# A change to a kernel

A Trainium2 kernel in Tile. Each change is traced through the code before it is run; then its result is given, and at the end why.

## The inputs

From the reference program:

~~~python
D_MODEL = 2048
BATCH = 1
SEQ = 256
DEPTH = 1
N_MIXERS = 3
N_HEADS = 16
HEAD_DIM = D_MODEL // N_HEADS
D_FF = 4 * D_MODEL
CONV_WIDTH = 31
MOBA_BLOCK = 256
MOBA_TOPK = 3
MOBA_Q_CHUNK = 16
FOX_Q_BLOCK = 128
NORM_EPS = 1e-6
NEG_INF = -1e30
LAYER_MIXERS = tuple(i % N_MIXERS for i in range(DEPTH))
N_CONV = LAYER_MIXERS.count(0)
N_MOBA = LAYER_MIXERS.count(1)
N_FOX = LAYER_MIXERS.count(2)
HEAD_DIM_2 = 128
N_HEADS_A = D_MODEL // 256
N_KV_A = max(1, N_HEADS_A // 4)
N_HEADS_B = D_MODEL // 256
GRID_W = 64
NA_ROWS = 8
NA_COLS = 16
Q_BLOCK = 128
ROPE_THETA = 10000.0
ROPE_AXIS_DIM = HEAD_DIM_2 // 2
D_FF_2 = -(-(8 * D_MODEL) // (3 * 256)) * 256
IN_SPLITS = (
    N_HEADS_A * HEAD_DIM_2,
    N_KV_A * HEAD_DIM_2,
    N_KV_A * HEAD_DIM_2,
    N_HEADS_B * HEAD_DIM_2,
    N_HEADS_B * HEAD_DIM_2,
    N_HEADS_B * HEAD_DIM_2,
    D_MODEL,
    D_MODEL,
)
D_IN = sum(IN_SPLITS)
_drawn_inputs = setup_inputs
def setup_inputs(seed=0):
    out = dict(first_inputs(seed))
    for name, value in second_inputs(seed + 1).items():
        if name != "x":
            out[name + "_2"] = value
    return out
def setup_inputs(seed=0):
    import zlib
    import numpy as np
    out = dict(_drawn_inputs(seed))
    spreads = {}
    factors = {'norm1_g': 4.596,
     'norm2_g': 3.33,
     'conv_b_in': 4.764,
     'conv_ln_g': 4.229,
     'conv_ln_b': 4.739,
     'conv_b_out': 2.927,
     'b_ada_2': 5.749,
     'norm1_w_2': 8.0,
     'q_norm_w_2': 8.0,
     'k_norm_w_2': 8.0,
     'nat_rpb_2': 51.242,
     'norm2_w_2': 6.909,
     'conv_dw_b': 3.667}
    for name, (base, spread) in spreads.items():
        noise = np.random.default_rng([zlib.crc32(name.encode()), seed]).standard_normal(out[name].shape)
        drawn = base * np.exp(spread * noise) if base else spread * noise
        out[name] = jnp.asarray(drawn.astype(out[name].dtype))
    for name, factor in factors.items():
        out[name] = (out[name] * factor).astype(out[name].dtype)
    return out
~~~

## The kernel

This version passes the check below.

~~~python
import math
from contextlib import ExitStack
import numpy as np
import concourse.bass as bass
import concourse.tile as tile
from concourse import mybir
F32 = mybir.dt.float32
F32R = mybir.dt.float32r
AF = mybir.ActivationFunctionType
ALU = mybir.AluOpType
AX = mybir.AxisListType
P = 128
D = 2048
KB = D // P
S = 256
HD = 128
GRID_W = 64
NA_ROWS = 8
NA_COLS = 16
CONV_W = 31
D_FF = 8192
D_FF2 = 5632
EPS = 1e-6
SCALE = HD ** -0.5
FF_GROUPS = (16, 14, 14)
_VEC = [
    ("c", 16), ("c_2", 16), ("norm1_g", 16), ("norm2_g", 16), ("mod_b", 96),
    ("conv_b_in", 32), ("conv_dw_b", 16), ("conv_ln_g", 16), ("conv_ln_b", 16),
    ("conv_b_out", 16), ("norm1_w_2", 16), ("norm2_w_2", 16), ("b_ada_2", 96),
    ("final_w_2", 16), ("q_norm_w_2", 1), ("k_norm_w_2", 1), ("conv_dw_w", 16 * CONV_W),
]
VOFF = {}
_o = 0
for _n, _w in _VEC:
    VOFF[_n] = _o
    _o += _w
NVEC = _o
C_COS, C_SIN, C_ROT, C_FLIP, C_ID, C_MASK, NCONST = 0, 256, 512, 640, 768, 896, 960
class Builder:
    def __init__(self, ctx, tc, a):
        self.tc, self.nc, self.a = tc, tc.nc, a
        pool = lambda n, b, **k: ctx.enter_context(tc.tile_pool(name=n, bufs=b, **k))
        self.big = pool("big", 1)
        self.wp = pool("wp", 4)
        self.sp = pool("sp", 4)
        self.tp = pool("tp", 8)
        self.ps = pool("ps", 5, space=bass.MemoryType.PSUM)
        self.n = 0
        self.jobs = []
    def nm(self, s):
        self.n += 1
        return f"{s}_{self.n}"
    def t1(self, w=S):
        return self.tp.tile([P, w], F32, tag="t1", name=self.nm("t1"))
    def t2(self):
        return self.tp.tile([P, 2, S], F32, tag="t2", bufs=2, name=self.nm("t2"))
    def small(self, w=16):
        return self.tp.tile([P, w], F32, tag="sm", bufs=4, name=self.nm("sm"))
    def keep(self, shape, name):
        return self.big.tile(shape, F32, tag=name, name=name)
    def mmps(self):
        return self.ps.tile([P, 2 * S], F32, tag="mm", name=self.nm("mm"))
    def aux(self):
        return self.ps.tile([P, 2 * S], F32, tag="aux", bufs=3, name=self.nm("aux"))
    def vec(self, name, i=0, n=1):
        o = VOFF[name] + i
        return self.vecs[:, o:o + n]
    def split(self, hi, lo, src):
        self.nc.scalar.copy(hi, src)
        self.nc.vector.tensor_tensor(out=lo, in0=src, in1=hi, op=ALU.subtract)
    def load_w(self, src, nk=16):
        w = self.wp.tile([P, nk, P], F32, tag="wf", name=self.nm("wf"))
        self.nc.sync.dma_start(out=w, in_=src.rearrange("p (k c) -> p k c", c=P))
        parts = []
        for k0 in range(0, nk, 8):
            n = min(8, nk - k0)
            wh = self.sp.tile([P, n, P], F32R, tag="wh", name=self.nm("wh"))
            wl = self.sp.tile([P, n, P], F32R, tag="wl", name=self.nm("wl"))
            self.split(wh, wl, w[:, k0:k0 + n, :])
            parts.append((wh, wl))
        return parts
    def mm(self, ps, w, k, x, first, last):
        wh, wl = w[k // 8]
        h, l = wh[:, k % 8, :], wl[:, k % 8, :]
        full = x.rearrange("p a t -> p (a t)")
        def main():
            self.nc.tensor.matmul(ps, lhsT=h, rhs=full, start=first, stop=last, skip_group_check=True)
        def corr():
            self.nc.tensor.matmul(ps[:, :S], lhsT=l, rhs=x[:, 0, :], start=False, stop=False, skip_group_check=True)
        if last:
            corr()
            main()
        else:
            main()
            corr()
    def mm_group(self, ws, x, ks, xs=None):
        xs = xs or ks
        pss = [self.mmps() for _ in ws]
        for i, (k, kx) in enumerate(zip(ks, xs)):
            for ps, w in zip(pss, ws):
                self.mm(ps, w, k, x[:, kx], i == 0, i == len(ks) - 1)
        return pss
    def linear(self, srcs, x, nk, evict, step=None, lead=3):
        j = 0
        while j < len(srcs):
            g = lead if j == 0 else 1
            g = min(g, len(srcs) - j)
            ws = [self.load_w(srcs[j + i], nk) for i in range(g)]
            pss = self.mm_group(ws, x, list(range(nk)))
            for i in range(g):
                evict(j + i, pss[i])
                if step:
                    step()
            j += g
    def total(self, ps, bias=None, scale=1.0):
        nc = self.nc
        tb, s = self.t1(), self.t1()
        if bias is None:
            nc.scalar.copy(tb, ps[:, S:])
        else:
            nc.scalar.activation(tb, ps[:, S:], AF.Identity, bias=bias)
        nc.vector.tensor_tensor(out=s, in0=ps[:, :S], in1=tb, op=ALU.add)
        return s
    def mod_part(self, src, part, cvec, bias, out):
        nc = self.nc
        acc = self.wp.tile([P, D], F32, tag="acc", bufs=1, name=self.nm("acc"))
        for k in range(KB):
            w = self.wp.tile([P, D], F32, tag="wf", name=self.nm("wm"))
            nc.sync.dma_start(out=w, in_=src[k * P:(k + 1) * P, part * D:(part + 1) * D])
            if k == 0:
                nc.vector.tensor_scalar_mul(acc, w, cvec[:, k:k + 1])
            else:
                nc.vector.scalar_tensor_tensor(out=acc, in0=w, scalar=cvec[:, k:k + 1], in1=acc,
                                               op0=ALU.mult, op1=ALU.add)
            yield
        red = self.small()
        for g in range(4):
            tr = self.aux()
            for j in range(4):
                nc.tensor.transpose(tr[:, j * P:(j + 1) * P], acc[:, (4 * g + j) * P:(4 * g + j + 1) * P], self.ident)
            nc.vector.tensor_reduce(out=red[:, 4 * g:4 * g + 4], in_=tr.rearrange("p (j k) -> p j k", k=P),
                                    op=ALU.add, axis=AX.X)
        nc.vector.tensor_add(out=out, in0=red, in1=bias)
        yield
    def run(self, gen):
        for _ in gen:
            pass
    def step(self, n=1):
        for _ in range(n):
            while self.jobs:
                try:
                    next(self.jobs[0])
                    break
                except StopIteration:
                    self.jobs.pop(0)
    def flush(self):
        while self.jobs:
            self.step()
    def rsqrt(self, v):
        nc = self.nc
        y, t = self.t1(), self.t1()
        nc.scalar.activation(y, v, AF.Ln)
        nc.scalar.activation(y, y, AF.Exp, scale=-0.5)
        nc.vector.tensor_tensor(out=t, in0=y, in1=y, op=ALU.mult)
        nc.vector.scalar_tensor_tensor(out=t, in0=t, scalar=-0.5, in1=v, op0=ALU.mult, op1=ALU.mult)
        r = self.t1()
        nc.vector.scalar_tensor_tensor(out=r, in0=t, scalar=1.5, in1=y, op0=ALU.add, op1=ALU.mult)
        return r
    def rstd(self, ps):
        v = self.t1()
        self.nc.vector.tensor_scalar_add(v, ps, EPS)
        return self.rsqrt(v)
    def sq_into(self, ps, src, first, last, ones=None):
        sq = self.t1()
        self.nc.scalar.activation(sq, src, AF.Square)
        self.nc.tensor.matmul(ps, lhsT=self.ones_d if ones is None else ones, rhs=sq, start=first, stop=last)
    def norm_to(self, dst, ps, a, b):
        nc = self.nc
        r = self.rstd(ps)
        for kb in range(KB):
            h = self.t1()
            nc.vector.tensor_tensor(out=h, in0=self.x[:, kb], in1=r, op=ALU.mult)
            h2 = self.t1()
            nc.scalar.activation(h2, h, AF.Identity, scale=a[:, kb:kb + 1], bias=b[:, kb:kb + 1])
            self.split(dst[:, kb, 0], dst[:, kb, 1], h2)
    def gain(self, name, sc, g):
        t = self.keep([P, 16], name)
        self.nc.vector.scalar_tensor_tensor(out=t, in0=sc, scalar=1.0, in1=g, op0=ALU.add, op1=ALU.mult)
        return t
    def actHL(self, tag):
        return self.big.tile([P, KB, 2, S], F32R, tag=tag, name=self.nm(tag))
    def head_norm_rope(self, q, w, out):
        nc = self.nc
        ps = self.aux()
        self.sq_into(ps[:, :S], q, True, True, ones=self.ones_h)
        r = self.rstd(ps[:, :S])
        qn = self.t1()
        nc.vector.scalar_tensor_tensor(out=qn, in0=q, scalar=w, in1=r, op0=ALU.mult, op1=ALU.mult)
        rot = self.aux()
        nc.tensor.matmul(rot[:, :S], lhsT=self.rot, rhs=qn, start=True, stop=True)
        ta, tb = self.t1(), self.t1()
        nc.vector.tensor_tensor(out=ta, in0=qn, in1=self.cos, op=ALU.mult)
        nc.vector.tensor_tensor(out=tb, in0=rot[:, :S], in1=self.sin, op=ALU.mult)
        nc.vector.tensor_tensor(out=out, in0=ta, in1=tb, op=ALU.add)
    def tokens_first(self, v, out):
        nc = self.nc
        tr = self.aux()
        for kb in range(2):
            nc.tensor.transpose(tr[:, kb * P:(kb + 1) * P], v[:, kb * P:(kb + 1) * P], self.ident)
        nc.scalar.copy(out, tr[:, :S])
    def attend(self, q, k, v, dst, bias=None):
        nc = self.nc
        sc = self.aux()
        for b in range(2):
            nc.tensor.matmul(sc[:, b * S:(b + 1) * S], lhsT=q[:, b * P:(b + 1) * P], rhs=k,
                             start=(b == 0), stop=(b == 1), skip_group_check=True)
        p = self.t2()
        m, l = self.small(2), self.small(2)
        if bias is None:
            src = sc.rearrange("p (b k) -> p b k", b=2)
            scale = SCALE
        else:
            src = p
            scale = 1.0
            for b in range(2):
                nc.vector.scalar_tensor_tensor(out=p[:, b], in0=sc[:, b * S:(b + 1) * S], scalar=SCALE, in1=bias[b],
                                               op0=ALU.mult, op1=ALU.add)
        nc.vector.tensor_reduce(out=m, in_=src, op=ALU.max, axis=AX.X)
        nc.vector.tensor_scalar_mul(m, m, -scale)
        for b in range(2):
            nc.scalar.activation(p[:, b], src[:, b], AF.Exp, scale=scale, bias=m[:, b:b + 1],
                                 accum_out=l[:, b:b + 1])
        nc.vector.reciprocal(l, l)
        for b in range(2):
            nc.vector.tensor_scalar_mul(p[:, b], p[:, b], l[:, b:b + 1])
        tr = self.aux()
        for kb in range(2):
            for b in range(2):
                nc.tensor.transpose(tr[:, kb * S + b * P:kb * S + (b + 1) * P], p[:, b, kb * P:(kb + 1) * P], self.ident)
        pt = self.t2()
        nc.scalar.copy(pt.rearrange("p a t -> p (a t)"), tr)
        o = self.aux()
        for kb in range(2):
            nc.tensor.matmul(o[:, :S], lhsT=v[:, kb * P:(kb + 1) * P], rhs=pt[:, kb], start=(kb == 0), stop=(kb == 1))
        self.split(dst[:, 0], dst[:, 1], o[:, :S])
    def build(self):
        nc, a = self.nc, self.a
        vecs = self.vecs = self.keep([P, NVEC], "vecs")
        nc.sync.dma_start(out=vecs, in_=a["vecs"])
        const = self.keep([P, NCONST], "const")
        nc.sync.dma_start(out=const, in_=a["const"])
        self.cos, self.sin = const[:, C_COS:C_COS + S], const[:, C_SIN:C_SIN + S]
        self.rot, self.flip = const[:, C_ROT:C_ROT + P], const[:, C_FLIP:C_FLIP + P]
        self.ident = const[:, C_ID:C_ID + P]
        mask = const[:, C_MASK:C_MASK + GRID_W]
        self.ones_d = self.keep([P, P], "ones_d")
        nc.vector.memset(self.ones_d, 1.0 / D)
        self.ones_h = self.keep([P, P], "ones_h")
        nc.vector.memset(self.ones_h, 1.0 / HD)
        x = self.x = self.keep([P, KB, S], "x")
        nc.sync.dma_start(out=x, in_=a["xT"].rearrange("p (k t) -> p k t", t=S))
        sc = self.keep([P, 32], "silu_c")
        nc.scalar.activation(sc, vecs[:, 0:32], AF.Silu)
        mods = self.keep([P, 192], "mods")
        mod = lambda b, i: mods[:, b * 96 + i * 16:b * 96 + (i + 1) * 16]
        def mod_job(b, i):
            return self.mod_part(a["mod_w"] if b == 0 else a["w_ada"], i, sc[:, b * 16:(b + 1) * 16],
                                 self.vec("mod_b" if b == 0 else "b_ada_2", i * 16, 16), mod(b, i))
        SH1, SC1, G1, SH2, SC2, G2 = range(6)
        st = self.aux()
        for kb in range(KB):
            self.sq_into(st[:, :S], x[:, kb], kb == 0, kb == KB - 1)
        self.run(mod_job(0, SC1))
        self.run(mod_job(0, SH1))
        a1 = self.gain("a1", mod(0, SC1), self.vec("norm1_g", 0, 16))
        h = self.actHL("hHL")
        self.norm_to(h, st[:, :S], a1, mod(0, SH1))
        self.jobs = [mod_job(0, SC2), mod_job(0, SH2), mod_job(0, G1)]
        co = self.big.tile([P, KB, S], F32, tag="m", name="co")
        half = {}
        mean = self.aux()
        def conv_block(i, u):
            dst = co[:, i]
            w = lambda j: self.vec("conv_dw_w", i * CONV_W + j)
            nc.vector.tensor_scalar(out=dst, in0=u, scalar1=w(CONV_W - 1), scalar2=self.vec("conv_dw_b", i),
                                    op0=ALU.mult, op1=ALU.add)
            for j in range(CONV_W - 2, -1, -1):
                s = CONV_W - 1 - j
                nc.vector.scalar_tensor_tensor(out=dst[:, s:], in0=u[:, :S - s], scalar=w(j), in1=dst[:, s:],
                                               op0=ALU.mult, op1=ALU.add)
            nc.tensor.matmul(mean[:, :S], lhsT=self.ones_d, rhs=dst, start=(i == 0), stop=(i == KB - 1))
        def ev_in(j, ps):
            i, gate = j // 2, j % 2
            s = self.total(ps, bias=self.vec("conv_b_in", i + 16 * gate))
            if not gate:
                half[i] = s
            else:
                sg = self.t1()
                nc.scalar.activation(sg, s, AF.Sigmoid)
                u = self.tp.tile([P, S], F32, tag="u", bufs=2, name=self.nm("u"))
                nc.vector.tensor_tensor(out=u, in0=half.pop(i), in1=sg, op=ALU.mult)
                conv_block(i, u)
        self.linear([a["conv_in"][(j // 2) + 16 * (j % 2)] for j in range(32)], h, KB, ev_in,
                    step=lambda: self.step(2))
        self.flush()
        mu = self.t1()
        nc.scalar.copy(mu, mean[:, :S])
        var = self.aux()
        for kb in range(KB):
            nc.vector.tensor_tensor(out=co[:, kb], in0=co[:, kb], in1=mu, op=ALU.subtract)
            self.sq_into(var[:, :S], co[:, kb], kb == 0, kb == KB - 1)
        r = self.rstd(var[:, :S])
        s = self.actHL("uHL")
        for kb in range(KB):
            nc.vector.tensor_tensor(out=co[:, kb], in0=co[:, kb], in1=r, op=ALU.mult)
            t = self.t1()
            nc.scalar.activation(t, co[:, kb], AF.Silu, scale=self.vec("conv_ln_g", kb),
                                 bias=self.vec("conv_ln_b", kb))
            self.split(s[:, kb, 0], s[:, kb, 1], t)
        def residual(j, ps, g, bias=None, stat=None):
            t = self.total(ps, bias)
            nc.vector.scalar_tensor_tensor(out=x[:, j], in0=t, scalar=g[:, j:j + 1], in1=x[:, j],
                                           op0=ALU.mult, op1=ALU.add)
            if stat is not None:
                self.sq_into(stat, x[:, j], j == 0, j == KB - 1)
        g1 = self.keep([P, 16], "g1")
        nc.vector.tensor_scalar_add(g1, mod(0, G1), 1.0)
        st = self.aux()
        self.linear([a["conv_out"][j] for j in range(16)], s, KB,
                    lambda j, ps: residual(j, ps, g1, self.vec("conv_b_out", j), st[:, :S]))
        a2 = self.gain("a2", mod(0, SC2), self.vec("norm2_g", 0, 16))
        h = self.actHL("hHL")
        self.norm_to(h, st[:, :S], a2, mod(0, SH2))
        self.jobs = [mod_job(0, G2)] + [mod_job(1, i) for i in (SC1, SH1, G1, SC2, SH2, G2)]
        g2 = self.keep([P, 16], "g2")
        st = self.aux()
        for g in range(4):
            u = self.actHL("uHL")
            def ev_up(j, ps, u=u):
                t, r, v = self.total(ps), self.t1(), self.t1()
                nc.scalar.activation(r, t, AF.Relu)
                nc.vector.tensor_tensor(out=v, in0=r, in1=r, op=ALU.mult)
                self.split(u[:, j, 0], u[:, j, 1], v)
            self.linear([a["w1"][g * 16 + j] for j in range(16)], h, KB, ev_up, step=lambda: self.step(1),
                        lead=3 if g == 0 else 1)
            if g == 0:
                self.step(1)
                nc.vector.tensor_scalar_add(g2, mod(0, G2), 1.0)
            last = g == 3
            self.linear([a["w2"][j][:, g * D:(g + 1) * D] for j in range(16)], u, KB,
                        lambda j, ps, last=last: residual(j, ps, g2, None, st[:, :S] if last else None),
                        step=lambda: self.step(1), lead=1)
        self.flush()
        a3 = self.gain("a3", mod(1, SC1), self.vec("norm1_w_2", 0, 16))
        h = self.actHL("hHL")
        self.norm_to(h, st[:, :S], a3, mod(1, SH1))
        att = self.big.tile([P, 8 * 6 * GRID_W + 4 * S], F32, tag="m", name="att")
        bias = att[:, :8 * 6 * GRID_W].rearrange("p (h i c) -> p h i c", h=8, i=6)
        kv = att[:, 8 * 6 * GRID_W:].rearrange("p (n t) -> p n t", n=4)
        rpb = a["rpb"]
        for hh in range(8):
            raw = self.t2()
            raw = raw.rearrange("p a t -> p (a t)")[:, :6 * GRID_W]
            for rl in range(2):
                src = bass.AP(tensor=rpb.tensor, offset=(hh * 15 + 5 - rl) * 127, ap=[[1, 64], [127, 6], [1, 64]])
                nc.sync.dma_start(out=raw[rl * 64:(rl + 1) * 64].rearrange("p (i c) -> p i c", i=6), in_=src)
            ps = self.aux()
            nc.tensor.matmul(ps[:, :6 * GRID_W], lhsT=self.flip, rhs=raw, start=True, stop=True)
            nc.vector.tensor_tensor(out=bias[:, hh], in0=ps[:, :6 * GRID_W].rearrange("p (i c) -> p i c", i=6),
                                    in1=mask.unsqueeze(1).to_broadcast([P, 6, GRID_W]), op=ALU.add)
        y = self.actHL("uHL")
        order = [8, 9, 10, 11] + list(range(8))
        for i in range(8):
            order += [12 + i, 20 + i, 28 + i]
        tmp = {}
        def ev_qkv(j, ps):
            blk = order[j]
            t = self.total(ps)
            if blk in (8, 9):
                self.head_norm_rope(t, self.vec("k_norm_w_2"), kv[:, blk - 8])
            elif blk in (10, 11):
                self.tokens_first(t, kv[:, blk - 8])
            elif blk < 8:
                q = self.t1()
                self.head_norm_rope(t, self.vec("q_norm_w_2"), q)
                self.attend(q, kv[:, blk // 4], kv[:, 2 + blk // 4], y[:, blk])
            elif blk < 28:
                tmp[blk] = t
            else:
                i = blk - 28
                v = self.t1()
                self.tokens_first(t, v)
                bb = bias[:, i].rearrange("p i c -> p (i c)")
                self.attend(tmp.pop(12 + i), tmp.pop(20 + i), v, y[:, 8 + i],
                            bias=(bb[:, 2 * GRID_W:6 * GRID_W], bb[:, :4 * GRID_W]))
        self.linear([a["win"][b] for b in order], h, KB, ev_qkv)
        m = self.actHL("m")
        for j in range(16):
            ga = self.mm_group([self.load_w(a["win"][36 + j])], h, list(range(16)))[0]
            sa, sb = self.t1(), self.t1()
            nc.scalar.activation(sa, self.total(ga), AF.Sigmoid)
            gb = self.mm_group([self.load_w(a["win"][52 + j])], h, list(range(16)))[0]
            nc.scalar.activation(sb, self.total(gb), AF.Sigmoid)
            w = self.load_w(a["oab"][j])
            oa = self.total(self.mm_group([w], y, list(range(8)))[0])
            nc.vector.tensor_tensor(out=sa, in0=oa, in1=sa, op=ALU.mult)
            ob = self.total(self.mm_group([w], y, list(range(8, 16)))[0])
            nc.vector.tensor_tensor(out=sb, in0=ob, in1=sb, op=ALU.mult)
            nc.vector.tensor_tensor(out=sa, in0=sa, in1=sb, op=ALU.add)
            self.split(m[:, j, 0], m[:, j, 1], sa)
        st = self.aux()
        self.linear([a["wout"][j] for j in range(16)], m, KB,
                    lambda j, ps: residual(j, ps, mod(1, G1), None, st[:, :S]), lead=1)
        a4 = self.gain("a4", mod(1, SC2), self.vec("norm2_w_2", 0, 16))
        h = self.actHL("hHL")
        self.norm_to(h, st[:, :S], a4, mod(1, SH2))
        st = self.aux()
        f0 = 0
        for gi, n in enumerate(FF_GROUPS):
            u = self.actHL("uHL")
            tmp = {}
            def ev_ff(j, ps, u=u, tmp=tmp):
                t = self.total(ps)
                if j % 2 == 0:
                    g = self.t1()
                    nc.scalar.activation(g, t, AF.Silu)
                    tmp[j] = g
                else:
                    g = tmp.pop(j - 1)
                    v = self.t1()
                    nc.vector.tensor_tensor(out=v, in0=t, in1=g, op=ALU.mult)
                    self.split(u[:, j // 2, 0], u[:, j // 2, 1], v)
            self.linear([(a["wg"] if j % 2 == 0 else a["wu"])[f0 + j // 2] for j in range(2 * n)], h, KB, ev_ff,
                        lead=3 if gi == 0 else 1)
            last = gi == 2
            self.linear([a["wd"][j][:, f0 * P:(f0 + n) * P] for j in range(16)], u, n,
                        lambda j, ps, last=last: residual(j, ps, mod(1, G2), None, st[:, :S] if last else None),
                        lead=1)
            f0 += n
        r = self.rstd(st[:, :S])
        out = a["out"].rearrange("p (k t) -> p k t", t=S)
        for kb in range(KB):
            nc.vector.scalar_tensor_tensor(out=x[:, kb], in0=x[:, kb], scalar=self.vec("final_w_2", kb), in1=r,
                                           op0=ALU.mult, op1=ALU.mult)
            if kb % 4 == 3:
                nc.sync.dma_start(out=out[:, kb - 3:kb + 1], in_=x[:, kb - 3:kb + 1])
def _constants():
    f = np.float32
    t = np.arange(S)
    inv = (f(10000.0) ** (-np.arange(0, 64, 2, dtype=f) / f(64))).astype(f)
    ang = np.concatenate([(t // GRID_W).astype(f)[:, None] * inv, (t % GRID_W).astype(f)[:, None] * inv], axis=1)
    c = np.zeros((P, NCONST), f)
    c[:, C_COS:C_COS + S] = np.repeat(np.cos(ang).T, 2, axis=0)
    c[:, C_SIN:C_SIN + S] = np.repeat(np.sin(ang).T, 2, axis=0)
    for i in range(HD // 2):
        c[2 * i + 1, C_ROT + 2 * i] = -1.0
        c[2 * i, C_ROT + 2 * i + 1] = 1.0
    for r in range(2):
        for i in range(GRID_W):
            c[r * GRID_W + GRID_W - 1 - i, C_FLIP + r * GRID_W + i] = 1.0
    c[:, C_ID:C_ID + P] = np.eye(P, dtype=f)
    col = np.arange(P) % GRID_W
    cs = np.clip(col - NA_COLS // 2, 0, GRID_W - NA_COLS)[:, None]
    kc = np.arange(GRID_W)[None]
    c[:, C_MASK:C_MASK + GRID_W] = np.where((kc >= cs) & (kc < cs + NA_COLS), 0.0, -1e30)
    return c
def _blocks(w):
    k, n = w.shape
    return np.ascontiguousarray(w.reshape(k // P, P, n // P, P).transpose(2, 1, 0, 3)).reshape(n // P, P, k)
def _layout(i):
    i = {k: np.asarray(v) for k, v in i.items()}
    cols = []
    for name, w in _VEC:
        v = i[name]
        if name == "conv_dw_w":
            v = v[0].reshape(CONV_W, KB, P).transpose(2, 1, 0).reshape(P, -1)
        else:
            v = v.reshape(w, P).T
        cols.append(v)
    return {
        "vecs": np.ascontiguousarray(np.concatenate(cols, axis=1)),
        "const": _constants(),
        "xT": np.ascontiguousarray(i["x"][0].reshape(S, KB, P).transpose(2, 1, 0)).reshape(P, KB * S),
        "rpb": np.pad(i["nat_rpb_2"][0], ((0, 0), (0, 0), (48, 48))),
        "mod_w": np.ascontiguousarray(i["mod_w"][0]),
        "w_ada": np.ascontiguousarray(i["w_ada_2"][0]),
        "conv_in": _blocks(i["conv_w_in"][0]),
        "conv_out": _blocks(i["conv_w_out"][0]),
        "w1": _blocks(i["mlp_w1"][0]),
        "w2": _blocks(i["mlp_w2"][0]),
        "win": _blocks(i["w_in_2"][0]),
        "oab": np.concatenate([_blocks(i["w_oa_2"][0]), _blocks(i["w_ob_2"][0])], axis=2),
        "wout": _blocks(i["w_out_2"][0]),
        "wg": _blocks(i["w_ffn_gate_2"][0]),
        "wu": _blocks(i["w_ffn_up_2"][0]),
        "wd": _blocks(i["w_ffn_down_2"][0]),
    }
def kernel(**inputs):
    import concourse.bacc as bacc
    from concourse.bass_utils import run_bass_kernel_spmd
    arrays = _layout(inputs)
    nc = bacc.Bacc("TRN2", target_bir_lowering=False, num_devices=1)
    a = {}
    for name, arr in arrays.items():
        a[name] = nc.dram_tensor(f"in_{name}_dram", arr.shape, mybir.dt.from_np(arr.dtype), kind="ExternalInput").ap()
    a["out"] = nc.dram_tensor("out_0_dram", (P, KB * S), F32, kind="ExternalOutput").ap()
    with tile.TileContext(nc) as tc, ExitStack() as ctx:
        Builder(ctx, tc, a).build()
    r = run_bass_kernel_spmd(nc, [{f"in_{n}_dram": v for n, v in arrays.items()}], core_ids=[0])
    o = np.asarray(r.results[0]["out_0_dram"])
    return np.ascontiguousarray(o.reshape(P, KB, S).transpose(2, 1, 0)).reshape(1, S, D)
~~~

## The check

Each version is built for the chip and then run in the instruction-level simulator with its race detector on. The run must end, and the outputs must be finite and agree with the reference within bounds. A version can fail by a data race, a semaphore race, a deadlock, NaN or inf, wrong values, a read of memory that it has not written, or a refusal by the build. The simulator fills memory that was never written with NaN and refuses most reads of bytes that still belong to an earlier tile. Tile gives a tile its slot at its first write; tiles of one tag take their slots in the order in which the code first writes them, while other ready work may be reordered; a deadlock over slots is found when the kernel is built.

## Change 1, to the kernel above

~~~diff
--- before.py
+++ after.py
@@ -47,6 +47,8 @@
         self.ps = pool("ps", 5, space=bass.MemoryType.PSUM)
         self.n = 0
         self.jobs = []
+        self.rate = self.due = 0.0
+        self.stages = []
     def nm(self, s):
         self.n += 1
         return f"{s}_{self.n}"
@@ -142,20 +144,51 @@
                                     op=ALU.add, axis=AX.X)
         nc.vector.tensor_add(out=out, in0=red, in1=bias)
         yield
+    def mod_part_pe(self, src, part, cpad, bias, out):
+        nc = self.nc
+        row = self.aux()
+        for k in range(KB):
+            w = self.wp.tile([P, D], F32, tag="wf", name=self.nm("wm"))
+            nc.sync.dma_start(out=w, in_=src[k * P:(k + 1) * P, part * D:(part + 1) * D])
+            for j in range(4):
+                nc.tensor.matmul(row[32 * j:32 * j + 32, :], lhsT=cpad[:, k], rhs=w[:, j * 512:(j + 1) * 512],
+                                 start=(k == 0), stop=(k == KB - 1), skip_group_check=True)
+            yield
+        rows = self.t2().rearrange("p a t -> p (a t)")
+        nc.scalar.copy(rows, row)
+        tr = self.aux()
+        for b in range(4):
+            nc.tensor.transpose(tr[:, b * P:(b + 1) * P], rows[:, b * P:(b + 1) * P], self.ident)
+        nc.vector.tensor_tensor(out=out.rearrange("p (j b) -> p j b", j=4),
+                                in0=tr.rearrange("p (b j c) -> p j b c", b=4, j=4)[:, :, :, 0],
+                                in1=bias.rearrange("p (j b) -> p j b", j=4), op=ALU.add)
+        yield
     def run(self, gen):
         for _ in gen:
             pass
-    def step(self, n=1):
-        for _ in range(n):
+    def pace(self, rate):
+        self.rate = rate
+    def step(self, n=None):
+        self.due += self.rate if n is None else n
+        while self.due >= 1 and self.jobs:
+            self.due -= 1
             while self.jobs:
                 try:
                     next(self.jobs[0])
                     break
                 except StopIteration:
                     self.jobs.pop(0)
+        if not self.jobs:
+            self.due = 0.0
     def flush(self):
         while self.jobs:
-            self.step()
+            self.step(1)
+    def advance(self):
+        for g in list(self.stages):
+            try:
+                next(g)
+            except StopIteration:
+                self.stages.remove(g)
     def rsqrt(self, v):
         nc = self.nc
         y, t = self.t1(), self.t1()
@@ -196,18 +229,21 @@
         r = self.rstd(ps[:, :S])
         qn = self.t1()
         nc.vector.scalar_tensor_tensor(out=qn, in0=q, scalar=w, in1=r, op0=ALU.mult, op1=ALU.mult)
+        yield
         rot = self.aux()
         nc.tensor.matmul(rot[:, :S], lhsT=self.rot, rhs=qn, start=True, stop=True)
         ta, tb = self.t1(), self.t1()
         nc.vector.tensor_tensor(out=ta, in0=qn, in1=self.cos, op=ALU.mult)
         nc.vector.tensor_tensor(out=tb, in0=rot[:, :S], in1=self.sin, op=ALU.mult)
         nc.vector.tensor_tensor(out=out, in0=ta, in1=tb, op=ALU.add)
+        yield
     def tokens_first(self, v, out):
         nc = self.nc
         tr = self.aux()
         for kb in range(2):
             nc.tensor.transpose(tr[:, kb * P:(kb + 1) * P], v[:, kb * P:(kb + 1) * P], self.ident)
         nc.scalar.copy(out, tr[:, :S])
+        yield
     def attend(self, q, k, v, dst, bias=None):
         nc = self.nc
         sc = self.aux()
@@ -233,16 +269,19 @@
         nc.vector.reciprocal(l, l)
         for b in range(2):
             nc.vector.tensor_scalar_mul(p[:, b], p[:, b], l[:, b:b + 1])
+        yield
         tr = self.aux()
         for kb in range(2):
             for b in range(2):
                 nc.tensor.transpose(tr[:, kb * S + b * P:kb * S + (b + 1) * P], p[:, b, kb * P:(kb + 1) * P], self.ident)
         pt = self.t2()
         nc.scalar.copy(pt.rearrange("p a t -> p (a t)"), tr)
+        yield
         o = self.aux()
         for kb in range(2):
             nc.tensor.matmul(o[:, :S], lhsT=v[:, kb * P:(kb + 1) * P], rhs=pt[:, kb], start=(kb == 0), stop=(kb == 1))
         self.split(dst[:, 0], dst[:, 1], o[:, :S])
+        yield
     def build(self):
         nc, a = self.nc, self.a
         vecs = self.vecs = self.keep([P, NVEC], "vecs")
@@ -263,6 +302,13 @@
         nc.scalar.activation(sc, vecs[:, 0:32], AF.Silu)
         mods = self.keep([P, 192], "mods")
         mod = lambda b, i: mods[:, b * 96 + i * 16:b * 96 + (i + 1) * 16]
+        co = self.big.tile([P, KB * S + KB * 32], F32, tag="m", name="co")
+        cpad = co[:, KB * S:].rearrange("p (k c) -> p k c", c=32)
+        co = co[:, :KB * S].rearrange("p (k t) -> p k t", t=S)
+        nc.vector.memset(cpad, 0.0)
+        nc.vector.tensor_copy(cpad[:, :, 0:1], sc[:, 0:16].unsqueeze(2))
+        def mod_job_pe(i):
+            return self.mod_part_pe(a["mod_w"], i, cpad, self.vec("mod_b", i * 16, 16), mod(0, i))
         def mod_job(b, i):
             return self.mod_part(a["mod_w"] if b == 0 else a["w_ada"], i, sc[:, b * 16:(b + 1) * 16],
                                  self.vec("mod_b" if b == 0 else "b_ada_2", i * 16, 16), mod(b, i))
@@ -270,13 +316,13 @@
         st = self.aux()
         for kb in range(KB):
             self.sq_into(st[:, :S], x[:, kb], kb == 0, kb == KB - 1)
-        self.run(mod_job(0, SC1))
-        self.run(mod_job(0, SH1))
+        self.run(mod_job_pe(SC1))
+        self.run(mod_job_pe(SH1))
         a1 = self.gain("a1", mod(0, SC1), self.vec("norm1_g", 0, 16))
         h = self.actHL("hHL")
         self.norm_to(h, st[:, :S], a1, mod(0, SH1))
-        self.jobs = [mod_job(0, SC2), mod_job(0, SH2), mod_job(0, G1)]
-        co = self.big.tile([P, KB, S], F32, tag="m", name="co")
+        self.jobs = [mod_job_pe(G1), mod_job_pe(SC2), mod_job_pe(SH2)]
+        self.pace(1.4)
         half = {}
         mean = self.aux()
         def conv_block(i, u):
@@ -301,8 +347,7 @@
                 nc.vector.tensor_tensor(out=u, in0=half.pop(i), in1=sg, op=ALU.mult)
                 conv_block(i, u)
         self.linear([a["conv_in"][(j // 2) + 16 * (j % 2)] for j in range(32)], h, KB, ev_in,
-                    step=lambda: self.step(2))
-        self.flush()
+                    step=self.step)
         mu = self.t1()
         nc.scalar.copy(mu, mean[:, :S])
         var = self.aux()
@@ -310,6 +355,7 @@
             nc.vector.tensor_tensor(out=co[:, kb], in0=co[:, kb], in1=mu, op=ALU.subtract)
             self.sq_into(var[:, :S], co[:, kb], kb == 0, kb == KB - 1)
         r = self.rstd(var[:, :S])
+        self.flush()
         s = self.actHL("uHL")
         for kb in range(KB):
             nc.vector.tensor_tensor(out=co[:, kb], in0=co[:, kb], in1=r, op=ALU.mult)
@@ -331,7 +377,8 @@
         a2 = self.gain("a2", mod(0, SC2), self.vec("norm2_g", 0, 16))
         h = self.actHL("hHL")
         self.norm_to(h, st[:, :S], a2, mod(0, SH2))
-        self.jobs = [mod_job(0, G2)] + [mod_job(1, i) for i in (SC1, SH1, G1, SC2, SH2, G2)]
+        self.jobs = [mod_job(0, G2)] + [mod_job(1, i) for i in (SC1, SH1, G1)]
+        self.pace(17 / 16)
         g2 = self.keep([P, 16], "g2")
         st = self.aux()
         for g in range(4):
@@ -339,17 +386,17 @@
             def ev_up(j, ps, u=u):
                 t, r, v = self.total(ps), self.t1(), self.t1()
                 nc.scalar.activation(r, t, AF.Relu)
-                nc.vector.tensor_tensor(out=v, in0=r, in1=r, op=ALU.mult)
+                nc.scalar.activation(v, r, AF.Square)
                 self.split(u[:, j, 0], u[:, j, 1], v)
-            self.linear([a["w1"][g * 16 + j] for j in range(16)], h, KB, ev_up, step=lambda: self.step(1),
+            self.linear([a["w1"][g * 16 + j] for j in range(16)], h, KB, ev_up, step=self.step,
                         lead=3 if g == 0 else 1)
             if g == 0:
-                self.step(1)
+                self.pace(0.47)
                 nc.vector.tensor_scalar_add(g2, mod(0, G2), 1.0)
             last = g == 3
             self.linear([a["w2"][j][:, g * D:(g + 1) * D] for j in range(16)], u, KB,
                         lambda j, ps, last=last: residual(j, ps, g2, None, st[:, :S] if last else None),
-                        step=lambda: self.step(1), lead=1)
+                        step=self.step, lead=1)
         self.flush()
         a3 = self.gain("a3", mod(1, SC1), self.vec("norm1_w_2", 0, 16))
         h = self.actHL("hHL")
@@ -373,34 +420,53 @@
         for i in range(8):
             order += [12 + i, 20 + i, 28 + i]
         tmp = {}
+        def gqa(t, blk):
+            q = self.t1()
+            yield from self.head_norm_rope(t, self.vec("q_norm_w_2"), q)
+            yield from self.attend(q, kv[:, blk // 4], kv[:, 2 + blk // 4], y[:, blk])
+        def nat(q, k, t, i):
+            v = self.t1()
+            yield from self.tokens_first(t, v)
+            bb = bias[:, i].rearrange("p i c -> p (i c)")
+            yield from self.attend(q, k, v, y[:, 8 + i], bias=(bb[:, 2 * GRID_W:6 * GRID_W], bb[:, :4 * GRID_W]))
         def ev_qkv(j, ps):
             blk = order[j]
             t = self.total(ps)
             if blk in (8, 9):
-                self.head_norm_rope(t, self.vec("k_norm_w_2"), kv[:, blk - 8])
+                g = self.head_norm_rope(t, self.vec("k_norm_w_2"), kv[:, blk - 8])
             elif blk in (10, 11):
-                self.tokens_first(t, kv[:, blk - 8])
+                g = self.tokens_first(t, kv[:, blk - 8])
             elif blk < 8:
-                q = self.t1()
-                self.head_norm_rope(t, self.vec("q_norm_w_2"), q)
-                self.attend(q, kv[:, blk // 4], kv[:, 2 + blk // 4], y[:, blk])
+                g = gqa(t, blk)
             elif blk < 28:
                 tmp[blk] = t
+                g = None
             else:
                 i = blk - 28
-                v = self.t1()
-                self.tokens_first(t, v)
-                bb = bias[:, i].rearrange("p i c -> p (i c)")
-                self.attend(tmp.pop(12 + i), tmp.pop(20 + i), v, y[:, 8 + i],
-                            bias=(bb[:, 2 * GRID_W:6 * GRID_W], bb[:, :4 * GRID_W]))
-        self.linear([a["win"][b] for b in order], h, KB, ev_qkv)
+                g = nat(tmp.pop(12 + i), tmp.pop(20 + i), t, i)
+            self.advance()
+            if g is not None:
+                self.stages.append(g)
+        self.jobs = [mod_job(1, SC2), mod_job(1, SH2)]
+        self.pace(0.4)
+        self.linear([a["win"][b] for b in order], h, KB, ev_qkv, step=self.step)
         m = self.actHL("m")
+        def gates(j):
+            out = []
+            for b in (36 + j, 52 + j):
+                g = self.t1()
+                nc.scalar.activation(g, self.total(self.mm_group([self.load_w(a["win"][b])], h, list(range(16)))[0]),
+                                     AF.Sigmoid)
+                out.append(g)
+                self.advance()
+            return out
+        nxt = gates(0)
         for j in range(16):
-            ga = self.mm_group([self.load_w(a["win"][36 + j])], h, list(range(16)))[0]
-            sa, sb = self.t1(), self.t1()
-            nc.scalar.activation(sa, self.total(ga), AF.Sigmoid)
-            gb = self.mm_group([self.load_w(a["win"][52 + j])], h, list(range(16)))[0]
-            nc.scalar.activation(sb, self.total(gb), AF.Sigmoid)
+            sa, sb = nxt
+            if j < 15:
+                nxt = gates(j + 1)
+            while self.stages:
+                self.advance()
             w = self.load_w(a["oab"][j])
             oa = self.total(self.mm_group([w], y, list(range(8)))[0])
             nc.vector.tensor_tensor(out=sa, in0=oa, in1=sa, op=ALU.mult)
@@ -408,12 +474,16 @@
             nc.vector.tensor_tensor(out=sb, in0=ob, in1=sb, op=ALU.mult)
             nc.vector.tensor_tensor(out=sa, in0=sa, in1=sb, op=ALU.add)
             self.split(m[:, j, 0], m[:, j, 1], sa)
+            self.step(1.2)
+        self.flush()
         st = self.aux()
         self.linear([a["wout"][j] for j in range(16)], m, KB,
                     lambda j, ps: residual(j, ps, mod(1, G1), None, st[:, :S]), lead=1)
         a4 = self.gain("a4", mod(1, SC2), self.vec("norm2_w_2", 0, 16))
         h = self.actHL("hHL")
         self.norm_to(h, st[:, :S], a4, mod(1, SH2))
+        self.jobs = [mod_job(1, G2)]
+        self.pace(0.6)
         st = self.aux()
         f0 = 0
         for gi, n in enumerate(FF_GROUPS):
@@ -431,7 +501,7 @@
                     nc.vector.tensor_tensor(out=v, in0=t, in1=g, op=ALU.mult)
                     self.split(u[:, j // 2, 0], u[:, j // 2, 1], v)
             self.linear([(a["wg"] if j % 2 == 0 else a["wu"])[f0 + j // 2] for j in range(2 * n)], h, KB, ev_ff,
-                        lead=3 if gi == 0 else 1)
+                        step=self.step, lead=3 if gi == 0 else 1)
             last = gi == 2
             self.linear([a["wd"][j][:, f0 * P:(f0 + n) * P] for j in range(16)], u, n,
                         lambda j, ps, last=last: residual(j, ps, mod(1, G2), None, st[:, :S] if last else None),
~~~

### Trace

1. Hunks in diff order.
- `__init__`: `rate`, `due`, `stages`; Python state only.
- `mod_part_pe`: PSUM `aux` (`row`, `tr`), tags `wf` and `t2`, operand `cpad`, writes a 16-column slice of `mods`.
- `pace`/`step`/`flush`/`advance`: fractional stepping of `jobs`; one stage per call for `stages`.
- `head_norm_rope`, `tokens_first`, `attend` become generators.
- `co` moves earlier and gains 512 columns for `cpad`, tag `m`.
- Conv: PE jobs for SC1, SH1, then G1, SC2, SH2 at 1.4; `flush` moves after `rstd(var)`.
- MLP: fewer jobs, rates 17/16 then 0.47, Square on ScalarE.
- QKV: staged heads, jobs SC2 and SH2 of block 1 at 0.4.
- Gates are computed one j ahead, with `step(1.2)` and `flush`.
- FFN: job G2 of block 1 at 0.6.

2. `cpad` content. `nc.vector.memset(cpad, 0.0)` writes [128,16,32]; `tensor_copy(cpad[:, :, 0:1], sc[:, 0:16].unsqueeze(2))` fills column 0, shapes [128,16,1] on both sides. `sc` holds Silu of `vecs[:, 0:32]`, and columns 0–15 are `c`. Every byte of `cpad` is written before the first matmul. Tag `m` was sized by `actHL("m")`, 16·2·256·4 = 32768 bytes; the new `co` takes (4096+512)·4 = 18432 bytes, so no space is added.

3. The matmul `row[32*j:32*j+32, :]`: lhsT [128,32], rhs [128,512], output 32 partitions by 512 fp32, one bank. Starts are 0, 32, 64, 96. The Trainium skill's TensorE page lists those output starts as the column tiles. Can the four `start=(k == 0)` flags spoil each other's sums? The PSUM page gives the zero region as bank by written quadrants; j=0 clears partitions 0–31, j=3 clears 96–127, so each group owns its quadrant. K is 128 for all, so different row tiles do not meet in the bank.

4. Index check. `row[32j, n]` sums c·w over all k for column j·512+n; the other 31 rows of each quadrant are zero. All 128 partitions are written, so `nc.scalar.copy(rows, row)` reads nothing unwritten. Transpose b puts `rows[32j+c, b*128+q]` at `tr[q, b*128+32j+c]`. The view `"p (b j c) -> p j b c"` at c=0 gives [p,j,b], the value of column (4j+b)·128+p. Output `(j b)` column 4j+b matches the bias order. First: j=0,b=0 → column 0; middle: j=2,b=1 → 9; last: j=3,b=3 → 15. One input is PSUM, which VectorE allows.

5. `aux` slots (3). In the start-up runs, `st` stays live until `norm_to`; `row` and then `tr` make at most three. In the conv loop `row` of G1 starts in the first `step`, `mean` at j=1, `tr` after `row` is copied: at most three. After 32 evictions, 44 steps of 51 are done, so SH2 is at trip 10 with its `row` open. `mean` ends at `nc.scalar.copy(mu, ...)`, then `var` opens; the flush needs `tr` only after `row` has been copied. Three suffice. `t2` is used only for `rows` here.

6. Could a modulation be read before it is written? `flush` precedes `g1` and `a2`, so G1, SC2, SH2 are written. It also leaves `due` at 0.0 through `if not self.jobs`. In the MLP, `mod_job(0, G2)` has 16+1 yields. Sixteen evictions at 1.0625 (exact in binary) give 17.0, and `while self.due >= 1` runs 17 units; the 17th executes `tensor_add(out=out...)`. That happens in the last `step` of the w1 `linear`, before `tensor_scalar_add(g2, mod(0, G2), 1.0)`. The margin is nil but sufficient.

7. Later jobs: SC1, SH1, G1 of block 1 need 51 units; 112·0.47 = 52.6 are offered, and `flush` follows before `a3`. SC2, SH2 need 34; 36·0.4 + 16·1.2 = 33.6, and the flush before `wout` completes the rest before `a4`. G2: 32·0.6 = 19.2 against 17, inside the first gate/up `linear`, before the first `wd` residual. `acc` has one slot, and only `jobs[0]` runs, so accumulators never overlap.

8. Staged heads: writes against reads. Calls 0–3 are blocks 8, 9, 10, 11. Block 9's rope stage runs at call 3, block 11's `tokens_first` at call 4. The first `gqa`, made at call 4, reads keys at call 7 and values at call 9. All `kv` slices exist by then. Blocks and indices pass as generator arguments, so no late binding shifts them. Every caller of the three new generators uses `yield from` or appends to `stages`.

9. `t2` slots (2). `p` spans a yield, as does `pt`. In steady `gqa`, at call c the oldest first: head c−5 reads `pt` in `o` and frees it; head c−4 has `p` and writes `pt` (two live), its transposes freeing `p`; head c−3 writes `p` (two live). The list order of `stages` keeps this. At the change of kind, head 11 does `o` at call 16 before nat 0 (made at call 14) writes `p` in that call. No third tile is needed.

10. `t1` slots (8). `gqa` at call c: `t`, `qn`, `q` of three heads plus `tb`, `s` of `total` make 5; scores free one `q`; rope gives `t, s, qn, ta, tb, q` = 6; the norm stage `t, s, q, v, y, t` = 6, and `r` follows with `v` dead. Change of kind, call 13: `qn, q0, k0, ta, tb, q` = 6. Nat, one call after creation: `q, k, t`, the previous `v`, `tb`, next `q` = 6. Tail, `gates(0)`: `q, k, t, v6, tb, s`, then `g` after `tb` is dead, at most 7. Loop body: `sa, sb`, two next gates, `tb, s` = 6. Since slots are given in code order and code-order liveness stays below 8, no cycle forms.

11. `aux`, `sm`, `mm` in this phase: every `aux` and `sm` tile lives inside one stage, at most two at once; `mm` has five slots with three groups in the lead. Weight tiles are consumed as before, except that mod tiles enter after an eviction, and their reader follows directly.

12. The tail: nat 7 is made at call 35; `gates(0)` runs its tokens and scores stages, `gates(1)` transposes and `o`, and `while self.stages` empties the list before `oab` reads `y`. `m`'s first write, in `self.split(m...)`, comes after the last read of `att`, so the shared slot can pass over. `co`/`cpad` likewise end before `att`.

13. Square in `ev_up`: `nc.scalar.activation(v, r, AF.Square)` is r·r again, SBUF to SBUF, already used by `sq_into`. Values agree.

14. Weighing. No fault was followed to a failure. The riskiest new access is `g2` reading `mod(0, G2)`, closed by `self.pace(17 / 16)` giving exactly 17 units; next is the quadrant-packed `row`, closed by the per-quadrant zero region. A residual doubt is a builder check on fp32 matmuls at output partition 96, which the Trainium skill's start list permits. The forecast is a pass.

Verdict before the run: it passes the check (chance of passing: 86 in 100).

### Result

The version passed the check.

## Why change 1 passed

A near version read memory that it had not written, or went out of bounds:

~~~text
RuntimeError: Attempt to read data for sbuf tensor uHL_1974_10913 (id: 1778) accessed memory that's potentially conflicting with
  - uHL_1598_9025 (line 224, 
~~~

From that version to this one:

~~~diff
--- before.py
+++ after.py
@@ -452,12 +452,20 @@
         self.linear([a["win"][b] for b in order], h, KB, ev_qkv, step=self.step)
         m = self.actHL("m")
+        def gates(j):
+            out = []
+            for b in (36 + j, 52 + j):
+                g = self.t1()
+                nc.scalar.activation(g, self.total(self.mm_group([self.load_w(a["win"][b])], h, list(range(16)))[0]),
+                                     AF.Sigmoid)
+                out.append(g)
+                self.advance()
+            return out
+        nxt = gates(0)
         for j in range(16):
-            ga = self.mm_group([self.load_w(a["win"][36 + j])], h, list(range(16)))[0]
-            self.advance()
-            sa, sb = self.t1(), self.t1()
-            nc.scalar.activation(sa, self.total(ga), AF.Sigmoid)
-            gb = self.mm_group([self.load_w(a["win"][52 + j])], h, list(range(16)))[0]
-            self.advance()
-            nc.scalar.activation(sb, self.total(gb), AF.Sigmoid)
+            sa, sb = nxt
+            if j < 15:
+                nxt = gates(j + 1)
+            while self.stages:
+                self.advance()
             w = self.load_w(a["oab"][j])
             oa = self.total(self.mm_group([w], y, list(range(8)))[0])
~~~

The easiest break is the last attention head. `nat` for i = 7 is appended in the last `ev_qkv` call, after that call's `self.advance()`. It writes `y[:, 15]` only in its fourth stage: tokens, scores, transposes, then the second matmul with `self.split(dst[:, 0], dst[:, 1], o[:, :S])`. At j = 0 the product over `list(range(8, 16))` reads that block.

In this version `gates(0)` and `gates(1)` each advance twice, which makes four, and `while self.stages:` guarantees the list is empty before `oab` is used, whatever the count.

The near version advanced only twice before j = 0 read `y`. Head i = 6 was done, having had three advances in `ev_qkv` and a fourth here; head i = 7 had reached only its scores. The message names a read of a `uHL` tile whose bytes conflict with an older `uHL` tile. The counter in the names shows that the newer tile is `y` and the older one the last MLP `u`: from that `u` to `y` the code makes 304 names in the two `linear` calls of g = 3, 18 in the modulation jobs run there, 37 for `h` and its norm, 16 for the bias tiles and 1 for `y`, and 1974 − 1598 is that sum, 376. Tile orders accesses as the code records them, so the later write could not protect that read.

The rule, from code and message: a deferred producer must be issued before its reader. The kernel before the change ran `attend` inline, which protected it there.

The trace in hindsight. Not one step is false. Step 12 decided it: four advances from `gates(0)` and `gates(1)`, then `while self.stages` before `oab` reads `y`; the recount agrees. Step 14 ranked `g2` and the packed `row` as the riskiest accesses and left out this drain, though the near version's run broke exactly there. The recounts of 17.0 units, 44 of 51 steps, 52.6 against 51 and 33.6 against 34 hold, as do the `t2` and `t1` slot counts. The pass settles step 14's doubt about fp32 output at partition 96 for the build and simulator only; on the chip it is not run.

To carry over. When inline work becomes generators advanced a stage at a time, count the advances that the last one appended gets before the first reader of its output, and look for a drain ahead of that reader.
